# A change to a kernel

A Trainium2 kernel in raw Bass. Each change is traced through the code before it is run; then its result is given, and at the end why.

## The inputs

From the reference program:

~~~python
D_MODEL = 1024
BATCH = 1
SEQ = 256
DEPTH = 2
N_MIXERS = 4
N_HEADS = 8
HEAD_DIM = D_MODEL // N_HEADS
ROPE_THETA = 10000.0
Q_BLOCK = 128
HG_CHUNK = 64
DA_HALF = HEAD_DIM // 2
NSA_GROUPS = 2
NSA_HPG = N_HEADS // NSA_GROUPS
CMP_BLOCK = 32
CMP_STRIDE = 16
SLC_BLOCK = 64
SLC_TOPK = 16
WINDOW = 512
NSA_Q_BLOCK = 64
D_FF = 2816
N_EXPERTS = 8
TOP_K = 2
D_FF_EXPERT = 3584
MOE_BLOCK = 128
LN_EPS = 1e-5
NEG = -1e30
FORCE = 1e9
DEEPNORM_ALPHA = (2 * DEPTH) ** 0.25
DEEPNORM_BETA = (8 * DEPTH) ** -0.25
N_A_LAYERS = DEPTH // 2
N_B_LAYERS = DEPTH - N_A_LAYERS
CONV_WIDTH = 31
N_HEADS_2 = 16
HEAD_DIM_2 = D_MODEL // N_HEADS_2
D_FF_2 = 4 * D_MODEL
D_PLE = 256
EPS = 1e-6
NEG_BIG = -1e30
_drawn_inputs = setup_inputs
def setup_inputs(seed=0):
    out = dict(first_inputs(seed))
    for name, value in second_inputs(seed + 1).items():
        if name != "x":
            out[name + "_2"] = value
    return out
def setup_inputs(seed=0):
    import zlib
    import numpy as np
    out = dict(_drawn_inputs(seed))
    spreads = {}
    factors = {'hg_lb': 8.0,
     'hg_norm_g': 8.0,
     'da_norm_g': 8.0,
     'mix_norm_2': 3.388,
     'conv_b_pw1_2': 8.0,
     'conv_b_dw_2': 4.07,
     'conv_ln_g_2': 3.149,
     'conv_ln_b_2': 8.0,
     'conv_b_pw2_2': 2.697,
     'kv_norm_2': 6.17,
     'ple_norm_2': 8.0}
    for name, (base, spread) in spreads.items():
        noise = np.random.default_rng([zlib.crc32(name.encode()), seed]).standard_normal(out[name].shape)
        drawn = base * np.exp(spread * noise) if base else spread * noise
        out[name] = __import__('jax').numpy.asarray(drawn.astype(out[name].dtype))
    for name, factor in factors.items():
        out[name] = (out[name] * factor).astype(out[name].dtype)
    return out
~~~

## The kernel

This version passes the check below. Parts that the changes do not touch are left out, as marked.

~~~python
import math
from contextlib import ExitStack
import numpy as np
import concourse.bass as bass
from concourse import mybir
P = 128
D = 1024
SEQ = 256
NB = SEQ // P
KT = D // P
NH = 8
DEPTH = 2
W = 512
HALF = W // 2
D_FF, D_FFE, D_FF2 = 2816, 3584, 4096
NE = 8
NH2, HD2 = 16, 64
D_PLE = 256
CONV = 31
LN_EPS, RMS_EPS = 1e-5, 1e-6
ALPHA = (2 * DEPTH) ** 0.25
LAM_INIT = 0.8 - 0.6 * math.exp(-0.3)
NEG = -1e30
RING = 3
RAW = 6
SPLITS = 3
CH = KT * W
MAX_EXTRA = SEQ * 2 // (P + 1)
F32 = mybir.dt.float32
F32R = mybir.dt.float32r
# ... lines 31 to 33 left out
AX = mybir.AxisListType
C_ID, C_AID, C_CAUS = 0, P, 2 * P
# ... lines 36 to 38 left out
C_KEY = C_IOTA + P
C_EVAL = C_KEY + NE
C_ONES = C_EVAL + NE
C_END = C_ONES + P
# ... lines 43 to 72 left out
    return np.repeat(np.eye(NH2, dtype=np.float32)[:, :, None], P, 2)
# ... lines 74 to 76 left out
        self.ready = [0] * RING
        self.chunk_ready = {}
# ... lines 79 to 89 left out
    def use(self, chunk, part, told=None):
# ... lines 91 to 129 left out
def _program(nc, t, ctx):
    def sb(name, shape, dt=F32):
        return ctx.enter_context(nc.sbuf_tensor(name, shape, dt))
    def sem(name):
        return ctx.enter_context(nc.semaphore(name))
    acc = ctx.enter_context(nc.psum_tensor("acc", [P, 4, W], F32))
    up = ctx.enter_context(nc.psum_tensor("up", [P, 2, W], F32))
    tp = ctx.enter_context(nc.psum_tensor("tp", [P, 2, W], F32))
    raw = sb("raw", [P, RAW, CH // 2])
    ring = raw[:, 0:2 * RING, :].rearrange("p (c a) n -> p c (a n)", a=2)
    cst = sb("cst", [P, C_END])
    h = sb("h", [P, NB, D])
    xTh = sb("xTh", [P, KT, SEQ], F32R)
    xTl = sb("xTl", [P, KT, SEQ], F32R)
    big = sb("big", [P, H_END])
    rows = big[:, 0:2 * D]
    stage = sb("stage", [P, 2, W])
    half = sb("half", [P, 2, W])
    spare = sb("spare", [P, 2 * D])
    wh = sb("wh", [P, SPLITS, CH // 2], F32R)
    wl = sb("wl", [P, SPLITS, CH // 2], F32R)
    hTh = sb("hTh", [P, 2, W], F32R)
    hTl = sb("hTl", [P, 2, W], F32R)
    arena = sb("arena", [P, 5, 2 * D])
    cols = sb("cols", [P, 6, KT])
    rowcols = sb("rowcols", [P, 3, KT])
# ... lines 156 to 161 stand in the diff
    ss = sb("ss", [P, NB, NH])
    rs = sb("rs", [P, NB, NH])
    lam = sb("lam", [P, 4 * 64 + 8])
    gn = sb("gn", [P, P])
    att = sb("att", [P, 2, 8])
    rt = sb("rt", [P, 16, NB, NE])
    ex = sb("ex", [P, 8, NE])
    slot = sb("slot", [P, NB, NE + MAX_EXTRA])
    gate = sb("gate", [P, NB, NE + MAX_EXTRA])
    extra = sb("extra", [P, 1 + MAX_EXTRA])
    extra_i = sb("extra_i", [P, 1 + MAX_EXTRA], I32)
    fx = sb("fx", [P, 8, NB, NH2])
    ncT = sb("ncT", [NH2, SEQ])
    bf = sb("bf", [P, NH2])
    ident = cst[:, C_ID:C_ID + P]
    aident = cst[:, C_AID:C_AID + P]
    ones = cst[:, C_ONES:C_ONES + P]
    tri = big[:, H_TRI:H_TRI + P]
    iota = cst[:, C_IOTA:C_IOTA + P]
    causal = cst[:, C_CAUS:C_CAUS + 2 * P]
    accb = acc[:, :, :].rearrange("p (b n) w -> p b (n w)", b=NB)
    lf, qT_, kT_, v_, o_ = (arena[:, i, :] for i in range(5))
    as_tm = lambda a: a.rearrange("p (b n) -> p b n", b=NB)
    as_cm = lambda a: a.rearrange("p (k n) -> p k n", k=KT)
    lf, v, o = as_tm(lf), as_tm(v_), as_tm(o_)
    qT, kT = as_cm(qT_), as_cm(kT_)
    flat = lambda a: a.rearrange("p a b -> p (a b)")
    hg_raw = flat(arena[:, 3:5, :])[:, 0:3 * D].rearrange("p (r n) -> p r n", r=3)
    lb, omlb = spare[:, 0:D], spare[:, D:2 * D]
    HG_SLOT = 7 % RING
    hgA, hgB = (ring[:, HG_SLOT, i * 2 * D:(i + 1) * 2 * D].rearrange("p (i s n) -> p i s n", i=2, s=8) for i in range(2))
    hgS = flat(half[:, :, :]).rearrange("p (s n) -> p s n", s=8)
    hgX = stage[:, 0, 0:P]
    at_s = arena[:, 0, 0:D].rearrange("p (i c n) -> p i c n", i=2, c=2)
    at_p = arena[:, 0, D:2 * D].rearrange("p (i c n) -> p i c n", i=2, c=2)
# ... lines 197 to 213 left out
    def score_banks(n):
        return up if n % 2 == 0 else acc[:, 2:4, :]
    def ring_k(c, n=KT):
        return ring[:, c % RING, :].rearrange("p (k n) -> p k n", k=n)
    def ring_gu(c):
        return ring[:, c % RING, :].rearrange("p (k m n) -> p k m n", k=KT, m=2)
# ... lines 220 to 226 stand in the diff
    T_hgo = pl.take_turns(4)
    c_hgo = pl.new_chunks(2, one(2))
    pl.use_out(c_hgo)
    T_ff = pl.take_turns(4)
    FF_UNITS = D_FF // HALF
# ... lines 232 to 234 left out
    g_ff, t_ff = pl.take_steps([1] * (FF_UNITS * NB))
# ... lines 236 to 240 left out
    T_dao = pl.take_turns(4)
# ... lines 242 to 249 left out
    G, DN = 0, 1
# ... lines 251 to 269 left out
    T_cn = pl.take_turns(4)
    c_pw2 = pl.new_chunks(2, one(2))
    pl.use_out(c_pw2)
    after = []
# ... lines 274 to 290 left out
        d["g_ff"], d["t_ff"] = pl.take_steps([1] * 16)
# ... lines 292 to 300 left out
    def half_ready(eng, m, i, x):
        eng.wait_ge(m["ready"][x % RAW], i * (16 * slot_loads[x % RAW]) + 16 * sum(half_loads[x % RAW:x + 1:RAW]))
    w_ready = [sem(f"w_ready{s}") for s in range(RING)]
    s_hi = sem("s_hi")
    s_lo = sem("s_lo")
# ... lines 306 to 312 stand in the diff
    s_gn = sem("s_gn")
    s_lb = sem("s_lb")
    s_rows = sem("s_rows")
    s_rows_free = sem("s_rows_free")
    s_pe = sem("s_pe")
    s_headrow = sem("s_headrow")
    s_up = sem("s_up")
    s_act = sem("s_act")
    s_st = sem("s_st")
    s_T = sem("s_T")
# ... lines 323 to 327 left out
    d_ch = sem("d_ch")
    a_ch = sem("a_ch")
    s_lbA, s_lbD = sem("s_lbA"), sem("s_lbD")
    hg_m, hg_e, hg_ab, hg_s, hg_sm, hg_o, hg_sq, hg_og = (
        sem(n) for n in ("hg_decay", "hg_exp", "hg_scaled", "hg_scores", "hg_masked", "hg_out", "hg_square", "hg_gated"))
    at_S, at_sm, at_e, at_w, at_T, at_Te, at_O, at_sq, at_og = (
        sem(n) for n in ("at_scores", "at_masked", "at_exp", "at_weights", "at_turned", "at_copied", "at_out",
                         "at_square", "at_kept"))
    s_hn = sem("s_hn")
    s_rl, s_rp, s_ra, s_rd = sem("router_logits"), sem("router_places"), sem("router_act"), sem("router_done")
    moe = [{n: sem(f"{p}{n}") for n in ("picked", "gath", "xg", "turned", "giveT", "up", "act", "st", "T", "Te",
                                        "hi", "lo", "used", "xgh", "Th", "down", "ye", "give", "added")} for p in ("m_", "x_")]
    for m, p_ in zip(moe, ("m_", "x_")):
        m["ready"] = [sem(f"{p_}ready{r}") for r in range(RAW)]
# ... lines 342 to 347 stand in the diff
    def raw_half(q):
        c, part = pl.halves[q]
# ... lines 350 to 376 left out
    def _(sp):
        ld = lambda out, in_, s: sp.dma_start(out, in_).then_inc(s, 16)
        kp = lambda w: w.rearrange("(k p) n -> p k n", p=P)
# ... lines 380 to 382 left out
        def cols_chunk(c, w, col):
            wait_slot(c)
            ld(ring_k(c), kp(w[:, col:col + W]), w_ready[c % RING])
# ... lines 386 to 389 left out
        def rows_chunk(c, w, row, n):
            wait_slot(c)
            ld(ring_k(c, 4)[:, 0:n, :], kp(w[row:row + n * P, :]), w_ready[c % RING])
# ... lines 393 to 399 stand in the diff
            cols_chunk(c_hgo + i, t["hg_w_out"], i * W)
# ... lines 401 to 411 left out
        def expert(m, e, i):
            gw, uw, dw = (t[n][0, bass.ds(e, 1), :, :].rearrange("a k n -> (a k) n")
                          for n in ("moe_w_gate", "moe_w_up", "moe_w_down"))
            for x, (kind, u, part) in enumerate(HALVES):
                sp.wait_ge(m["lo"], i * NHALF + (x + 1))
                dst, ready = raw[:, x % RAW, :], m["ready"][x % RAW]
# ... lines 418 to 458 left out
    SMALL = 0
    @block.gpsimd
    def _(pool):
# ... lines 462 to 469 left out
        def load_rows(*srcs):
            for i, s in enumerate(srcs):
                pool.dma_start(rows[:, i * D:(i + 1) * D], bc(s)).then_inc(s_rows, 16)
        with nc.allow_non_contiguous_dma(reason="small parameters"):
# ... lines 474 to 483 left out
            for k in range(KT):
                small(wdw[:, k, :], t["conv_w_dw_2"][0][:, k * P:(k + 1) * P].rearrange("j p -> p j"))
# ... lines 486 to 498 stand in the diff
            pool.dma_start(cols[:, 5, :], t["ple_norm_2"][1].rearrange("(k p) -> p k", p=P)).then_inc(s_pe, 16)
            pool.wait_ge(s_up, after[1]["g_f"] + NB)
            pool.dma_start(headrow, t["headrow"]).then_inc(s_headrow, 16)
            pool.wait_ge(s_T, after[1]["T_o"] + 4)
            pool.dma_start(pe_tm, t["p_2"][1, 0].rearrange("(b p) n -> p b n", p=P)).then_inc(s_pe, 16)
    @block.scalar
    def _(act):
        f = nc.scalar.activation
        chain = 0
        def link(ins):
            nonlocal chain
            chain += 1
            ins.then_inc(a_ch, 1)
            act.wait_ge(a_ch, chain)
        def copy_turn(t_, out, in_):
            act.wait_ge(s_T, t_ + 1)
            f(out, in_, ACT.Copy).then_inc(s_Te, 1)
        nsplit, last_split = 0, before_moe
        def split(n=1):
            nonlocal nsplit
            for _ in range(n):
                q = nsplit
# ... lines 521 to 527 stand in the diff
                f(wh[:, q % SPLITS, :], raw_half(q), ACT.Copy).then_inc(s_hi, 1)
                nsplit += 1
        def turn_hi(tt, out, in_, **kw):
            act.wait_ge(s_T, tt + 1)
            f(out, in_, ACT.Copy, **kw).then_inc(s_Th, 1)
        def to_channels(t0, gain=None):
# ... lines 534 to 600 left out
        def mlp(g0, ts, gate, width, down_halves):
            for u in range(len(ts) // NB):
                split()
                for b in range(NB):
                    step_act(g0 + NB * u + b, half[:, b, 0:width], up[:, b, 0:width], gate)
                split()
                if u >= 1:
                    split(down_halves)
                for b in range(NB):
                    tt = ts[NB * u + b]
                    turn_hi(tt, hTh[:, b, 0:width], tp[:, tt % 2, 0:width])
        to_channels(T_ff)
        split(2)
        mlp(g_ff, t_ff, ACT.Silu, HALF, 1)
# ... lines 615 to 620 stand in the diff
            split()
# ... lines 622 to 625 left out
        def exps(n, b, base):
            w = P * (b + 1)
            act.wait_ge(at_sm, base + n + 1)
# ... lines 629 to 632 left out
        NA = NH * NB
# ... lines 634 to 650 left out
        layer_norms()
# ... lines 652 to 657 stand in the diff
                if x >= SPLITS:
# ... lines 659 to 663 left out
                f(wh[:, x % SPLITS, :], raw[:, x % RAW, :], ACT.Copy).then_inc(m["hi"], 1)
# ... lines 665 to 809 left out
    def _(dve):
        V = nc.vector
        chain = 0
        def link(ins):
            nonlocal chain
            chain += 1
            ins.then_inc(d_ch, 1)
            dve.wait_ge(d_ch, chain)
# ... lines 818 to 854 left out
        def split(n=1):
            nonlocal nsplit
            for _ in range(n):
                q = nsplit
                if q == last_split:
                    return
                dve.wait_ge(s_hi, q + 1)
                V.tensor_tensor(wl[:, q % SPLITS, :], raw_half(q), wh[:, q % SPLITS, :].bitcast(F32),
                                ALU.subtract).then_inc(s_lo, 1)
                nsplit += 1
# ... lines 865 to 872 left out
        def to_channels(t0, gain=None, src=None):
            for b in range(NB):
                for q in range(2):
                    tt = t0 + 2 * b + q
                    at = slice(4 * q, 4 * q + 4), slice(b * P, (b + 1) * P)
                    lo, hi = xTl[:, at[0], at[1]], xTh[:, at[0], at[1]]
# ... lines 879 to 881 left out
                    else:
                        wait_turn()
                        for k in range(4):
# ... lines 885 to 890 stand in the diff
        e3 = hg_raw
# ... lines 892 to 894 left out
        for r in range(3):
            ins = V.tensor_tensor(e3[:, r, :], e3[:, r, :], lb, ALU.subtract)
        ins.then_inc(s_lbD, 1)
# ... lines 898 to 909 stand in the diff
                hf = half[:, g % 2, :]
                st = stage[:, g % 2, :]
                wait_act()
                stage_free(g, last_turn[g % 2])
                if c in (2, 3):
# ... lines 915 to 920 left out
                    dve.wait_ge(s_lbA, 2 + NB * (c - 2) + b)
                    dve.sem_inc(s_st, 1)
                elif c < 2:
                    V.tensor_copy(st, hf).then_inc(s_st, 1)
                elif c < 6:
                    V.tensor_copy(v[:, b, (c - 4) * W:(c - 3) * W], hf).then_inc(s_st, 1)
                else:
                    V.tensor_tensor(o[:, b, (c - 6) * W:(c - 5) * W].rearrange("p (j n) -> p j n", n=P),
                                    hf.rearrange("p (j n) -> p j n", n=P),
                                    gn[:, :].unsqueeze(1).broadcast_to([P, 4, P]), ALU.mult).then_inc(s_st, 1)
# ... lines 931 to 939 stand in the diff
                dve.wait_ge(s_gn, 16)
        for n in range(NH * NB + 3):
            if n < NH * NB:
                j, b = n // NB, n % NB
                dve.wait_ge(hg_e, n + 1)
                if n == 0:
                    dve.wait_ge(s_Te, T_hgo)
# ... lines 947 to 983 left out
        def mlp(g0, ts, width, off, down_halves):
            for u in range(len(ts) // NB):
                split()
                for b in range(NB):
                    s = NB * u + b
                    wait_act()
                    if u >= 1:
                        dve.wait_ge(s_T, ts[s - NB] + 1)
                    V.tensor_tensor(stage[:, b, 0:width], half[:, b, 0:width], up[:, b, off:off + width],
                                    ALU.mult).then_inc(s_st, 1)
                split()
                if u >= 1:
                    split(down_halves)
                for b in range(NB):
                    turn_lo(hTl[:, b, 0:width], hTh[:, b, 0:width], tp[:, ts[NB * u + b] % 2, 0:width])
# ... lines 999 to 1002 left out
        dve.wait_ge(s_small, SMALL)
# ... lines 1004 to 1008 left out
        dve.sem_inc(s_lbD, 1)
        dve.wait_ge(s_lbA, 1 + 2 * NB + 1)
        link(V.tensor_tensor(lam[:, 258:259], lam[:, 257:258], lam[:, 256:257], ALU.subtract))
        link(V.tensor_scalar(lam[:, 259:260], lam[:, 258:259], -LAM_INIT, None, ALU.add))
# ... lines 1013 to 1018 stand in the diff
        for s in range(12):
# ... lines 1020 to 1024 left out
            if c < 4:
# ... lines 1026 to 1036 left out
                dve.sem_inc(s_st, 1)
            else:
                V.tensor_copy(v[:, b, (c - 4) * W:(c - 3) * W], src).then_inc(s_st, 1)
            if b == NB - 1:
                split()
        NA = NH * NB
        def maxima(n, w):
            link(V.tensor_reduce(att[:, n % 2, 0:2], at_s[:, n % 2, :, 0:w], AX.X, ALU.max, negate=True))
            dve.sem_inc(at_sm, 1)
        for n in range(NA + 3):
            if n < NA:
                b = n % NB
                w = P * (b + 1)
                dve.wait_ge(at_S, n + 1)
                if n >= 2:
                    dve.wait_ge(at_e, n - 1)
                link(V.scalar_tensor_tensor(at_s[:, n % 2, :, 0:w],
                                            score_banks(n)[:, :, 0:w], 0.125,
                                            causal[:, SEQ - w:SEQ].unsqueeze(1).broadcast_to([P, 2, w]), ALU.mult, ALU.add))
                maxima(n, w)
            if 1 <= n <= NA:
                m = n - 1
                w = P * (m % NB + 1)
                dve.wait_ge(at_e, m + 1)
                if m >= 2:
                    dve.wait_ge(at_T, m - 1)
                a = att[:, m % 2, :]
                link(V.reciprocal(a[:, 4:6], a[:, 2:4]))
                link(V.tensor_scalar(a[:, 5:6], a[:, 5:6], nlam, None, ALU.mult))
                st = stage[:, m % 2, 0:w]
                link(V.tensor_scalar(st, at_p[:, m % 2, 0, 0:w], a[:, 4:5], None, ALU.mult))
                link(V.scalar_tensor_tensor(st, at_p[:, m % 2, 1, 0:w], a[:, 5:6], st, ALU.mult, ALU.add))
                dve.sem_inc(at_w, 1)
            if 3 <= n:
                m = n - 3
                j, b = m // NB, m % NB
                dve.wait_ge(at_sq, m + 1)
                V.tensor_tensor(o[:, b, j * P:(j + 1) * P], acc[:, m % 2, 0:P], gn[:, :], ALU.mult).then_inc(at_og, 1)
        dve.wait_ge(at_og, NA)
# ... lines 1076 to 1081 left out
        L, one1, one2, w1, w2, tot, G = (rt[:, i] for i in range(7))
# ... lines 1083 to 1087 left out
        for mx, r, oh, wk, src in ((m1, r1, one1, w1, L), (m2, r2, one2, w2, w1)):
# ... lines 1089 to 1098 left out
        dve.sem_inc(s_ra, 1)
# ... lines 1100 to 1104 left out
        dve.wait_ge(s_rl, 2)
        link(V.tensor_tensor(w2, tot, up[:, 1, 0:NB * NE].rearrange("p (b n) -> p b n", b=NB), ALU.mult))
# ... lines 1107 to 1133 stand in the diff
            for b in range(NB):
                V.tensor_scalar(pick[:, b, :], iota, slot[:, b, bass.ds(i + first, 1)], None, ALU.is_equal)
# ... lines 1136 to 1150 left out
            for s in range(EU + 1):
# ... lines 1152 to 1162 left out
                V.tensor_tensor(stage[:, s % 2, 0:HALF], half[:, s % 2, 0:HALF], up[:, s % 2, HALF:W],
                                ALU.mult).then_inc(m["st"], 1)
# ... lines 1165 to 1167 left out
            for n in range(4):
                dve.wait_ge(m["give"], i * 4 + (n + 1))
                dve.wait_ge(m["added"], i * 4 + 1)
                yb = y[:, n // 2, (n % 2) * W:(n % 2 + 1) * W]
                V.tensor_tensor(yb, yb, acc[:, 2 + n % 2, :], ALU.add).then_inc(m["added"], 1)
# ... lines 1173 to 1182 stand in the diff
                expert(moe[1], j, NE)
            dve.wait_ge(moe[1]["added"], n_extra * 4 + 1)
# ... lines 1185 to 1191 stand in the diff
                    dve.sem_inc(s_nD, 1)
# ... lines 1193 to 1199 left out
        def tap(j, tiles):
            for k in tiles:
                src = uT[:, k, j:j + SEQ]
                if j == 0:
                    ins = V.tensor_scalar(cT[:, k, :], src, wdw[:, k, 0:1], rowcols[:, 0, k:k + 1], ALU.mult, ALU.add)
                else:
# ... lines 1206 to 1211 stand in the diff
        dve.wait_ge(s_rows, nrows[0])
# ... lines 1213 to 1249 left out
        for i, d in enumerate(after):
            if i == 1:
# ... lines 1252 to 1291 left out
                dve.sem_inc(f_D, 1)
                for n in range(NA + 3):
                    if n < NA:
                        j, b = n // NB, n % NB
                        w = P * (b + 1)
                        dve.wait_ge(at_S, NA + n + 1)
                        if n >= 2:
                            dve.wait_ge(at_e, NA + n - 1)
                        for c in range(2):
                            ins = V.scalar_tensor_tensor(at_s[:, n % 2, c, 0:w], score_banks(n)[:, c, 0:w],
                                                         cb[:, b, 2 * j + c:2 * j + c + 1], causal[:, SEQ - w:SEQ],
                                                         ALU.add, ALU.add)
                        link(ins)
                        maxima(n, w)
                    if 3 <= n:
                        m = n - 3
                        j, b = m // NB, m % NB
                        dve.wait_ge(at_O, NA + m + 1)
                        a = fx[:, 6, 0, 2 * (m % 4):2 * (m % 4) + 2]
                        V.tensor_tensor(o[:, b, j * P:(j + 1) * P].rearrange("p (c n) -> p c n", c=2),
                                        acc[:, m % 2, 0:P].rearrange("p (c n) -> p c n", c=2),
                                        a.unsqueeze(2).broadcast_to([P, 2, HD2]), ALU.mult).then_inc(at_og, 1)
                    if 1 <= n <= NA:
                        m = n - 1
                        dve.wait_ge(at_e, NA + m + 1)
                        link(V.reciprocal(fx[:, 6, 0, 2 * (m % 4):2 * (m % 4) + 2], att[:, m % 2, 2:4]))
                        dve.sem_inc(at_w, 1)
                dve.wait_ge(at_og, 2 * NA)
                dve.sem_inc(s_norm, NB)
                to_channels(d["T_o"])
                split(2)
# ... lines 1323 to 1353 left out
    def _(pe):
        mm = nc.tensor.matmul
# ... lines 1356 to 1370 left out
        def split_product(out, x_hi, x_lo, w_hi, w_lo, start, stop):
            mm(out, x_hi, w_hi, start=start, stop=False)
            mm(out, x_hi, w_lo, start=False, stop=False)
            return mm(out, x_lo, w_hi, start=False, stop=stop)
# ... lines 1375 to 1380 left out
        def half_products(out, b, w, part, start=True):
# ... lines 1382 to 1394 left out
        def unit(g0, c, t0, behind=None):
# ... lines 1396 to 1409 left out
            for b in range(NB):
                half_products(up[:, (g0 + b) % 2, :], b, w, 1).then_inc(s_up, 1)
        def project(g0, ts, chunks, t0, nk):
            def behind(c):
                for b in range(NB):
                    s = NB * c + b
                    if s >= 0 and ts[s] is not None:
                        turn_step(g0 + s, ts[s], nk)
# ... lines 1418 to 1429 stand in the diff
                for b in range(NB):
                    if part == 0:
                        xT_ready(b, t0)
                    ins = half_products(acc[:, 2 * b, :], b, w, part, False)
                ins.then_inc(s_used, 1)
            halves = [next_half(4) for _ in range(2)]
            for b in range(NB):
                for part, (q, w) in enumerate(halves):
                    pe.wait_ge(s_lo, q + 1)
                    ins = half_products(acc[:, 2 * b + 1, :], b, w, part, False)
                    if part == 1:
# ... lines 1441 to 1447 stand in the diff
                    pe.wait_ge(s_Te, ts[NB * u + b] + 1)
                for k in range(2):
                    t_ = slice((2 * x + k) * P, (2 * x + k + 1) * P)
                    for n in range(2):
                        c_ = slice(n * W, (n + 1) * W)
                        ins = split_product(acc[:, 2 * b + n, :], hTh[:, b, t_], hTl[:, b, t_], w[0][:, k, c_], w[1][:, k, c_],
                                            False, u == units - 1 and x == down_halves - 1 and k == 1)
                return ins
# ... lines 1456 to 1461 stand in the diff
                        pe.wait_ge(s_lo, q + 1)
                        for b in range(NB):
                            ins = down(u - 1, b, w, x, x == 0)
                        ins.then_inc(s_used, 1)
                if u < units:
                    for b in range(NB):
                        turn_step(g0 + NB * u + b, ts[NB * u + b], tiles)
            halves = [next_half(2) for _ in range(down_halves)]
            for b in range(NB):
                for x, (q, w) in enumerate(halves):
                    pe.wait_ge(s_lo, q + 1)
                    ins = down(units - 1, b, w, x, x == 0)
                    if x == down_halves - 1:
                        ins.then_inc(s_acc, 1)
                    elif b == NB - 1:
                        ins.then_inc(s_used, 1)
# ... lines 1478 to 1483 left out
        for n in range(NH * NB + 2):
# ... lines 1485 to 1509 left out
            if 2 <= n:
# ... lines 1511 to 1517 left out
                for l in range(8):
# ... lines 1519 to 1529 stand in the diff
        def attention(base, scores, turns, outs):
            for n in range(-1, NA + 2):
                if n + 1 < NA:
                    if n >= 1:
                        pe.wait_ge(at_sm, base + n)
                    scores(n + 1, (n + 1) // NB, (n + 1) % NB).then_inc(at_S, 1)
                if 1 <= n <= NA:
                    m = n - 1
                    pe.wait_ge(at_w, base + m + 1)
# ... lines 1539 to 1561 left out
            return ins
# ... lines 1563 to 1578 stand in the diff
        mm(up[:, 1, 0:NE], tri, tot[:, 0, :], start=True, stop=True)
# ... lines 1580 to 1582 left out
        mm(up[:, 1, 2 * NE:3 * NE], ones, tot[:, 1, :], start=False, stop=True).then_inc(s_rl, 1)
        def expert(m, i):
# ... lines 1585 to 1598 left out
            def gate_up(s, part):
                x = gate_half(s, part)
                split_ready(x)
                w_hi, w_lo = (w[:, x % SPLITS, :].rearrange("p (k n) -> p k n", k=4) for w in (wh, wl))
# ... lines 1603 to 1607 left out
            for s in range(EU + 1):
# ... lines 1609 to 1626 left out
                if s >= 1:
# ... lines 1628 to 1630 left out
                    w_hi, w_lo = (w[:, x % SPLITS, :].rearrange("p (k n) -> p k n", k=2) for w in (wh, wl))
# ... lines 1632 to 1671 left out
        for b in range(NB):
            for q in range(2):
                tt = T_cback + 2 * b + q
                turn_bank(tt)
# ... lines 1676 to 1683 stand in the diff
                project(d["g_kv"], d["t_kv"], 4, d["T_q"], 4)
                for b in range(NB):
# ... lines 1686 to 1694 stand in the diff
                pe.wait_ge(f_D, 2)
                pe.wait_ge(s_Te, d["T_o"])
# ... lines 1697 to 1699 left out
                mm(up[:, 0, NH2:2 * NH2], tri, lg[:, 1, :], start=False, stop=True).then_inc(f_C, 1)
# ... lines 1701 to 1720 left out
                def fox_outs(m, j, b):
                    for c in range(2):
                        for kb in range(b + 1):
                            at = (c * (b + 1) + kb) * P
                            ins = mm(acc[:, m % 2, c * HD2:(c + 1) * HD2], half[:, m % 2, at:at + P],
# ... lines 1726 to 1736 stand in the diff
                for b in range(NB):
# ... lines 1738 to 1774 left out
~~~

## The check

Each version is built for the chip and then run in the instruction-level simulator with its race detector on. The run must end, and the outputs must be finite and agree with the reference within bounds. A version can fail by a data race, a semaphore race, a deadlock, NaN or inf, wrong values, a read of memory that it has not written, or a refusal by the build. The simulator fills memory that was never written with NaN and refuses most reads of bytes that still belong to an earlier tile. The race detector takes semaphore waits and drains, with what follows from them, as order. Queue order serves between TensorE's matmuls and transposes, except in the row-tile case below; on another engine it does not order a compute instruction's write after an earlier compute instruction's read, whatever the distance. It also counts as data races, when nothing orders them, two engines on one PSUM bank and 32-partition quadrant, reads included; two matmuls from different row tiles of one tiling mode into one bank and quadrant; and two Pool instructions in which different Q7 cores both read or both write the same 16 partitions, the cores being counted from each operand's start partition. A wait on an engine's compute instruction covers its earlier compute instructions. Most reads of SBUF or PSUM bytes last written under another tensor's name are refused, padding included.

## Change 1, to the kernel above

~~~diff
--- before.py
+++ after.py
@@ -156,6 +156,8 @@
     wdw = sb("wdw", [P, KT, CONV])
     wr = sb("wr", [P, KT, NE])
     wf = sb("wf", [P, KT, NH2])
+    wrh, wrl = (sb(n, [P, KT, NE], F32R) for n in ("wrh", "wrl"))
+    wfh, wfl = (sb(n, [P, KT, NH2], F32R) for n in ("wfh", "wfl"))
     bnd = sb("bnd", [P, 2, 6])
     mv = sb("mv", [P, NB, 2])
     sc = sb("sc", [P, NB, 8])
@@ -220,7 +222,7 @@
     pl = Plan()
     one = lambda n: [1] * n
     T_x = pl.take_turns(4)
-    HG_CHUNKS = list(range(8))
+    HG_CHUNKS = [0, 1, 4, 5, 2, 3, 6, 7]
     c_hg = pl.new_chunks(8, one(8))
     g_hg, t_hg = pl.take_steps([c < 4 for c in HG_CHUNKS for _ in range(NB)])
     pl.use_project([c_hg + i for i in range(8)], g_hg)
@@ -306,7 +308,7 @@
     s_used = sem("s_used")
     s_Th = sem("s_Th")
     s_cst = sem("s_cst")
-    s_lbV = sem("s_lbV")
+    s_first = sem("s_first")
     s_big = sem("s_big")
     s_x = sem("s_x")
     s_small = sem("s_small")
@@ -342,6 +344,10 @@
     cv_dw, cv_n = sem("conv_done"), sem("conv_normed")
     cv_diag, cv_tap, cv_sum = sem("conv_diagonals"), sem("conv_taps"), sem("conv_sums")
     f_L, f_A, f_D, f_C, f_CT, f_ct = (sem(n) for n in ("f_logits", "f_act", "f_vec", "f_sum", "f_sumT", "f_sumT_sb"))
+    s_wh, s_wl = sem("s_wh"), sem("s_wl")
+    s_y = sem("s_y")
+    s_over = sem("s_over")
+    p_ch = sem("p_ch")
     s_xdone = sem("s_xdone")
     s_out = sem("s_out")
     told_by = {"used": s_used, "up": s_up, "acc": s_acc}
@@ -393,7 +399,12 @@
         ld(h[:, :, :], t["x"][0].rearrange("(b p) n -> p b n", p=P), s_x)
         ld(cst[:, :], t["consts"], s_cst)
         for i, c in enumerate(HG_CHUNKS):
-            cols_chunk(c_hg + i, t["hg_w_in"], c * W)
+            if i == 0:
+                for part, ready in enumerate((s_first, w_ready[0])):
+                    ld(ring_k(c_hg)[:, 4 * part:4 * part + 4, :],
+                       kp(t["hg_w_in"][part * (D // 2):(part + 1) * (D // 2), c * W:(c + 1) * W]), ready)
+            else:
+                cols_chunk(c_hg + i, t["hg_w_in"], c * W)
             if i == 2:
                 ld(big[:, :], t["hg_tables"], s_big)
         for i in range(2):
@@ -486,13 +497,46 @@
             pool.wait_ge(hg_o, NH * NB)
             load_rows(t["ln_g"][0, 0], t["ln_b"][0, 0])
             for i, s in enumerate(((t["ln_g"][0, 1], t["ln_b"][0, 1]), (t["ln_g"][1, 0], t["ln_b"][1, 0]),
-                                   (t["ln_g"][1, 1], t["ln_b"][1, 1]),
-                                   (t["conv_b_pw1_2"][0][0:D], t["conv_b_pw1_2"][0][D:2 * D]),
-                                   (t["conv_b_pw2_2"][0], t["final_norm_2"]))):
+                                   (t["ln_g"][1, 1], t["ln_b"][1, 1]))):
                 pool.wait_ge(s_rows_free, i + 1)
                 load_rows(*s)
                 if i == 0:
                     pool.dma_start(gn[:, :], bc(t["da_norm_g"])).then_inc(s_gn, 16)
+            chain = 0
+            def link(ins):
+                nonlocal chain
+                chain += 1
+                ins.then_inc(p_ch, 1)
+                pool.wait_ge(p_ch, chain)
+            def total(out, a):
+                for n in (4, 2):
+                    link(nc.gpsimd.tensor_tensor(a[..., 0:n], a[..., 0:n], a[..., n:2 * n], ALU.add))
+                link(nc.gpsimd.tensor_tensor(out, a[..., 0:1], a[..., 1:2], ALU.add))
+            over, rank = ex[:, 0, :], ex[:, 1, :]
+            w2 = rt[:, 4]
+            pool.wait_ge(s_over, 1)
+            link(nc.gpsimd.tensor_copy(rank, over))
+            for e in range(1, NE):
+                link(nc.gpsimd.tensor_tensor(rank[:, e:e + 1], rank[:, e - 1:e], over[:, e:e + 1], ALU.add))
+            link(nc.gpsimd.tensor_copy(extra[:, 0:1], rank[:, NE - 1:NE]))
+            for j in range(MAX_EXTRA):
+                oh, wk = ex[:, 2, :], rt[:, 12]
+                ohw = oh.unsqueeze(1).broadcast_to([P, NB, NE])
+                link(nc.gpsimd.tensor_scalar(oh, rank, float(j + 1), None, ALU.is_equal))
+                link(nc.gpsimd.tensor_tensor(oh, oh, over, ALU.mult))
+                link(nc.gpsimd.tensor_tensor(ex[:, 3, :], oh, cst[:, C_EVAL:C_EVAL + NE], ALU.mult))
+                total(extra[:, 1 + j:2 + j], ex[:, 3, :])
+                link(nc.gpsimd.tensor_tensor(wk, w2, ohw, ALU.mult))
+                total(slot[:, :, NE + j:NE + j + 1], wk)
+                link(nc.gpsimd.tensor_scalar(slot[:, :, NE + j], slot[:, :, NE + j], -1.0 - P, None, ALU.add))
+                link(nc.gpsimd.tensor_tensor(wk, gate[:, :, 0:NE], ohw, ALU.mult))
+                total(gate[:, :, NE + j:NE + j + 1], wk)
+            link(nc.gpsimd.tensor_copy(extra_i[:, :], extra[:, :]))
+            pool.sem_inc(s_rd, 1)
+            pool.wait_ge(s_rows_free, 4)
+            load_rows(t["conv_b_pw1_2"][0][0:D], t["conv_b_pw1_2"][0][D:2 * D])
+            pool.wait_ge(s_rows_free, 5)
+            load_rows(t["conv_b_pw2_2"][0], t["final_norm_2"])
             pool.wait_ge(s_T, T_cn + 4)
             pool.dma_start(pe_tm, t["p_2"][0, 0].rearrange("(b p) n -> p b n", p=P)).then_inc(s_pe, 16)
             pool.wait_ge(s_norm, N_AFTER[0]["h"] + NB)
@@ -521,7 +565,10 @@
                 if q == last_split:
                     return
                 c, part = pl.halves[q]
-                act.wait_ge(w_ready[c % RING], pl.chunk_ready[c])
+                if q == 0:
+                    act.wait_ge(s_first, 16)
+                else:
+                    act.wait_ge(w_ready[c % RING], pl.chunk_ready[c])
                 if q >= SPLITS and not before_moe <= q < before_moe + SPLITS:
                     told, count = pl.told[q - SPLITS]
                     act.wait_ge(told_by[told], count)
@@ -615,6 +662,8 @@
         layer_norms()
         act.wait_ge(s_lbD, 2 + 2 * NB + 1)
         f(lam[:, 256:258], lam[:, 256:258], ACT.Exp).then_inc(s_lbA, 1)
+        for w, w_hi in ((wr, wrh), (wf, wfh)):
+            f(w_hi[:, :, :], w[:, :, :], ACT.Copy).then_inc(s_wh, 1)
         to_channels(T_da)
         split(1)
         for c in range(6):
@@ -652,6 +701,7 @@
         to_channels(T_moe)
         act.wait_ge(s_ra, 1)
         f(rt[:, 7, :, 0:1], rt[:, 7, :, 0:1], ACT.Sigmoid).then_inc(s_rp, 1)
+        f(y, h[:, :, :], ACT.Copy, scale=ALPHA).then_inc(s_y, 1)
         def expert(m, i):
             def split_half(x):
                 half_ready(act, m, i, x)
@@ -885,6 +935,8 @@
                             ins = V.scalar_tensor_tensor(lo[:, k, :], x[:, k, :], cols[:, gain, 4 * q + k:4 * q + k + 1],
                                                          hi[:, k, :].bitcast(F32), ALU.mult, ALU.subtract)
                         ins.then_inc(s_Te, 1)
+        for m in moe:
+            dve.sem_inc(m["lo"], RAW)
         last_turn = [None, None]
         to_channels(T_x)
         split(2)
@@ -898,12 +950,6 @@
         split(SPLITS - 2)
         for i, c in enumerate(HG_CHUNKS):
             split()
-            if i == 0:
-                dve.wait_ge(s_lbA, 1)
-                link(V.tensor_tensor(lb, e3[:, 0, :], e3[:, 1, :], ALU.add))
-                link(V.tensor_tensor(lb, lb, e3[:, 2, :], ALU.add))
-            elif i == 1:
-                V.reciprocal(omlb[:, W:D], lb[:, W:D]).then_inc(s_lbV, 1)
             for b in range(NB):
                 s = NB * i + b
                 g = g_hg + s
@@ -931,9 +977,14 @@
                 last_turn[g % 2] = t_hg[s] if t_hg[s] is not None else last_turn[g % 2]
             split()
             if i == 0:
-                V.reciprocal(omlb[:, 0:W], lb[:, 0:W]).then_inc(s_lbV, 1)
+                dve.wait_ge(s_lbA, 1)
+                link(V.tensor_tensor(lb, e3[:, 0, :], e3[:, 1, :], ALU.add))
+                link(V.tensor_tensor(lb, lb, e3[:, 2, :], ALU.add))
             elif i == 1:
-                dve.wait_ge(s_lbV, 2)
+                link(V.reciprocal(omlb[:, 0:W], lb[:, 0:W]))
+            elif i == 2:
+                link(V.reciprocal(omlb[:, W:D], lb[:, W:D]))
+            elif i == 3:
                 link(V.tensor_tensor(lb, e3[:, 0, :], omlb, ALU.mult))
                 link(V.tensor_scalar(omlb, lb, -1.0, 1.0, ALU.mult, ALU.add))
                 dve.sem_inc(s_lbD, 1)
@@ -1013,6 +1064,9 @@
         nlam = lam[:, 259:260]
         dve.wait_ge(s_gn, 32)
         link(V.tensor_scalar(gn[:, :], gn[:, :], 1.0 - LAM_INIT, None, ALU.mult))
+        dve.wait_ge(s_wh, 2)
+        for w, w_hi, w_lo in ((wr, wrh, wrl), (wf, wfh, wfl)):
+            V.tensor_tensor(w_lo[:, :, :], w[:, :, :], w_hi[:, :, :].bitcast(F32), ALU.subtract).then_inc(s_wl, 1)
         tmp = flat(half[:, :, :]).rearrange("p (i u n) -> p i u n", i=4, u=8)
         to_channels(T_da)
         split(1)
@@ -1107,27 +1161,8 @@
         link(V.tensor_scalar(slot[:, :, 0:NE], w2, -1.0, None, ALU.add))
         over, rank = ex[:, 0, :], ex[:, 1, :]
         link(V.tensor_scalar(over, up[:, 1, NB * NE:(NB + 1) * NE], float(P), None, ALU.is_gt))
-        link(V.tensor_copy(rank, over))
-        for e in range(1, NE):
-            link(V.tensor_tensor(rank[:, e:e + 1], rank[:, e - 1:e], over[:, e:e + 1], ALU.add))
-        link(V.tensor_copy(extra[:, 0:1], rank[:, NE - 1:NE]))
-        for j in range(MAX_EXTRA):
-            oh, wk = ex[:, 2, :], rt[:, 12]
-            ohw = oh.unsqueeze(1).broadcast_to([P, NB, NE])
-            link(V.tensor_scalar(oh, rank, float(j + 1), None, ALU.is_equal))
-            link(V.tensor_tensor(oh, oh, over, ALU.mult))
-            link(V.tensor_tensor(ex[:, 3, :], oh, cst[:, C_EVAL:C_EVAL + NE], ALU.mult))
-            link(V.tensor_reduce(extra[:, 1 + j:2 + j], ex[:, 3, :], AX.X, ALU.add))
-            link(V.tensor_tensor(wk, w2, ohw, ALU.mult))
-            link(V.tensor_reduce(slot[:, :, NE + j:NE + j + 1], wk, AX.X, ALU.add))
-            link(V.tensor_scalar(slot[:, :, NE + j], slot[:, :, NE + j], -1.0 - P, None, ALU.add))
-            link(V.tensor_tensor(wk, gate[:, :, 0:NE], ohw, ALU.mult))
-            link(V.tensor_reduce(gate[:, :, NE + j:NE + j + 1], wk, AX.X, ALU.add))
-        link(V.tensor_copy(extra_i[:, :], extra[:, :]))
-        for b in range(NB):
-            ins = V.tensor_scalar(y[:, b, :], h[:, b, :], ALPHA, None, ALU.mult)
-        link(ins)
-        dve.sem_inc(s_rd, 1)
+        dve.sem_inc(s_over, 1)
+        dve.wait_ge(s_y, 1)
         def expert(m, i, first):
             dve.wait_ge(m["gath"], i * 2 + 1)
             dve.wait_ge(m["turned"], i + 1)
@@ -1173,10 +1208,10 @@
         for m in moe:
             dve.sem_inc(m["added"], 1)
             dve.sem_inc(m["Te"], 1)
-            dve.sem_inc(m["lo"], RAW)
         with dve.Fori(0, NE) as i:
             expert(moe[0], i, 0)
         dve.wait_ge(moe[0]["added"], 4 * NE + 1)
+        dve.wait_ge(s_rd, 1)
         n_extra = dve.value_load(extra_i[0:1, 0:1], min_val=0, max_val=MAX_EXTRA)
         with dve.If(n_extra > 0):
             with dve.Fori(0, n_extra) as j:
@@ -1185,7 +1220,6 @@
             dve.sem_inc(s_xdone, 1)
         layer_norm(y)
         last_split = len(pl.halves)
-        split(1)
         def rms(dst, src_ready):
             for b in range(NB):
                 if src_ready:
@@ -1206,6 +1240,7 @@
                     ins = V.scalar_tensor_tensor(cT[:, k, :], src, wdw[:, k, j:j + 1], cT[:, k, :], ALU.mult, ALU.add)
             link(ins)
         rms(hn, True)
+        split(1)
         to_channels(T_cv, 0)
         split(2)
         nrows[0] += 32
@@ -1418,12 +1453,11 @@
             for c in range(chunks):
                 unit(g0, c, t0, behind)
             behind(chunks - 1)
-        def residual(scale):
-            for b in range(NB):
+        def residual(scale, blocks=range(NB)):
+            for b in blocks:
                 for n in range(2):
                     mm(acc[:, 2 * b + n, :], scale, h[:, b, n * W:(n + 1) * W], start=True, stop=False)
-        def out_product(t0, scale):
-            residual(scale)
+        def out_product(t0):
             for part in range(2):
                 q, w = next_half(4)
                 pe.wait_ge(s_lo, q + 1)
@@ -1441,7 +1475,7 @@
                         ins.then_inc(s_acc, 1)
                     elif b == NB - 1:
                         ins.then_inc(s_used, 1)
-        def mlp(g0, ts, t0, tiles, down_halves):
+        def mlp(g0, ts, t0, tiles, down_halves, scale):
             units = len(ts) // NB
             def down(u, b, w, x, ready):
                 if ready:
@@ -1456,6 +1490,8 @@
             for u in range(units + 1):
                 if u < units:
                     unit(g0, u, t0)
+                if u == 0:
+                    residual(scale)
                 if 1 <= u < units:
                     for x in range(down_halves):
                         q, w = next_half(2)
@@ -1519,11 +1555,11 @@
                     ins = mm(up[:, m % 2, 0:P], hgS[:, l, :], v[:, b, j * P:(j + 1) * P], start=(l == 0 and b == 0),
                              stop=(l == 7))
                 ins.then_inc(hg_o, 1)
+        residual(aident)
         turn_rows(T_hgo, o, normed(N_HGO))
-        out_product(T_hgo, aident)
+        out_product(T_hgo)
         turn_rows(T_ff, h, normed(N_LN0))
-        residual(aident)
-        mlp(g_ff, t_ff, T_ff, 2, 1)
+        mlp(g_ff, t_ff, T_ff, 2, 1, aident)
         turn_rows(T_da, h, normed(N_LN1))
         project(g_da, t_da, 6, T_da, 4)
         NA = NH * NB
@@ -1563,16 +1599,17 @@
         pe.wait_ge(s_Te, T_dao)
         pe.wait_ge(s_st, g_da + 12)
         attention(0, da_scores, da_turns, da_outs)
+        residual(aident, [1])
         turn_rows(T_dao, o, normed(N_DAO))
-        out_product(T_dao, aident)
+        residual(aident, [0])
+        out_product(T_dao)
         turn_rows(T_moe, h, normed(N_LN2))
-        pe.wait_ge(s_small, SMALL)
+        pe.wait_ge(s_wl, 2)
         for b in range(NB):
             xT_ready(b, T_moe)
             for k in range(KT):
-                for x in (xTh, xTl):
-                    ins = mm(up[:, 0, b * NE:(b + 1) * NE], x[:, k, b * P:(b + 1) * P].bitcast(F32), wr[:, k, :],
-                             start=(k == 0 and x is xTh), stop=(k == KT - 1 and x is xTl))
+                ins = split_product(up[:, 0, b * NE:(b + 1) * NE], xTh[:, k, b * P:(b + 1) * P], xTl[:, k, b * P:(b + 1) * P],
+                                    wrh[:, k, :], wrl[:, k, :], k == 0, k == KT - 1)
         ins.then_inc(s_rl, 1)
         pe.wait_ge(s_ra, 1)
         tot = rt[:, 5]
@@ -1676,8 +1713,9 @@
                 for k in range(4):
                     ins = nc.tensor.transpose(tp[:, tt % 2, k * P:(k + 1) * P], cT[:, 4 * q + k, b * P:(b + 1) * P], ident)
                 ins.then_inc(s_T, 1)
+        residual(ident)
         turn_rows(T_cn, ctm, normed(N_CB))
-        out_product(T_cn, ident)
+        out_product(T_cn)
         for i, d in enumerate(after):
             if i == 1:
                 turn_rows(d["T_q"], o, normed(N_AFTER[i]["q"]))
@@ -1686,9 +1724,8 @@
                     g = d["g_f"] + b
                     pe.wait_ge(s_st, g - 1)
                     for k in range(KT):
-                        for x in (xTh, xTl):
-                            ins = mm(up[:, g % 2, 0:NH2], x[:, k, b * P:(b + 1) * P].bitcast(F32), wf[:, k, :],
-                                     start=(k == 0 and x is xTh), stop=(k == KT - 1 and x is xTl))
+                        ins = split_product(up[:, g % 2, 0:NH2], xTh[:, k, b * P:(b + 1) * P], xTl[:, k, b * P:(b + 1) * P],
+                                            wfh[:, k, :], wfl[:, k, :], k == 0, k == KT - 1)
                     ins.then_inc(s_up, 1)
                 turn_rows(d["T_q2"], o, lambda b: None)
                 project(d["g_q"], d["t_q"], 2, d["T_q2"], 4)
@@ -1726,11 +1763,12 @@
                                      v[:, kb, (2 * j + c) * HD2:(2 * j + c + 1) * HD2], start=(kb == 0), stop=(kb == b))
                     return ins
                 attention(NA, fox_scores, fox_turns, fox_outs)
+                residual(ident, [1])
                 turn_rows(d["T_o"], o, normed(N_AFTER[i]["o"]))
-                out_product(d["T_o"], ident)
+                residual(ident, [0])
+                out_product(d["T_o"])
             turn_rows(d["T_f"], o, normed(N_AFTER[i]["f"]))
-            residual(ident)
-            mlp(d["g_ff"], d["t_ff"], d["T_f"], 4, 2)
+            mlp(d["g_ff"], d["t_ff"], d["T_f"], 4, 2, ident)
             pe.wait_ge(s_pe, 16 if i == 0 else 48)
             turn_bank(d["T_p"])
             for k in range(2):
~~~

### Trace

1. The hunks in order.
   - Tiles `wrh, wrl, wfh, wfl` are added, 192 columns or 768 bytes per partition.
   - `HG_CHUNKS` becomes 0,1,4,5,2,3,6,7.
   - `s_lbV` becomes `s_first`; `s_wh, s_wl, s_y, s_over, p_ch` are new.
   - SP loads chunk 0 in two parts.
   - Pool takes over the overflow work on `ex`, `rt`, `slot`, `gate`, `extra`.
   - ACT waits on `s_first` for q = 0, copies `wr`/`wf` to their high parts, and writes `y`.
   - DVE raises `m["lo"]` by RAW at its start, and the `lb`/`omlb` arithmetic is spread over i = 0..3.
   - DVE makes the low parts, signals `s_over`, waits `s_y` and `s_rd`, and moves one `split(1)`.
   - PE moves the `residual` calls (acc banks 0..3) and uses `split_product` for the router and the forget logits.

2. Chunk 0. Part 0 loads rows 0..511 with `s_first`, and part 1 the rest with `w_ready[0]`, each adding 16. ACT waits `s_first` 16 at q = 0. At q = 1 it waits `w_ready[0]` at the old count, since chunk 0 still adds 16 there. DVE splits only after `s_hi`. The counts agree.

3. Router weights. Does ACT read `wr` before it lands? DVE runs `dve.wait_ge(s_small, SMALL)` and later `dve.sem_inc(s_lbD, 1)`; ACT waits `s_lbD` at 2 + 2*NB + 1 = 7. The pre-softmax increments are 1 + 1 + 4, so the seventh is this one. `wrl` and `wfl` follow `s_wh` 2, and PE waits `s_wl` 2. Each new name is written before it is read.

4. Pool work. `over`, `w2` (`rt[:, 4]`, matching the unpack) and `gate` are linked on DVE before `s_over`. Each Pool instruction waits on `p_ch`, so consecutive Q7 work is ordered. `total` folds 8 to 4 to 2 to 1. All operands are SBUF starting at partition 0, so no PSUM operand reaches Pool. The extra columns at NE + j are disjoint from the slot columns 0..7 read in the main loop, and DVE loads `extra_i` after `s_rd` 1. Could row loads deadlock? Loads at free counts 1..3 precede the MoE; counts 4 and 5 come after `s_rd`. The third free belongs to the norm before routing, so there is no cycle.

5. `y`. ACT writes it after `s_ra`, and DVE waits `s_y` before the experts. The address of `y` is in left-out lines. The read of `h` follows the T_moe turns.

6. PE residuals. After attention, `residual(.., [1])` writes banks 2 and 3. The last odd score there is n = 15; DVE's linked read of it precedes `at_w` for m = 15, which PE awaited. Blocks [0] wait for `turn_rows` behind the norm signal, after DVE's `at_og` wait. In `mlp`, unit 0 uses `up`, so moving `residual` behind it keeps bank starts before the first `down`.

7. `dve.sem_inc(m["lo"], RAW)` now occurs before T_x. SP's `sp.wait_ge(m["lo"], i * NHALF + (x + 1))` for i = 0, x = 0..5 therefore passes at once, and `raw` slots 0..5 are the `ring`. Is there another guard against overwriting chunks still to be split? The call site lies in left-out lines, so this stays an open risk and cannot carry the verdict.

8. The chunk order. `hg_raw = flat(arena[:, 3:5, :])[:, 0:3 * D]`, so `e3[:, 0, :]` is `arena[:, 3, 0:1024]`. And `v_` is `arena[:, 3, :]`, viewed `(b n)`, so `v[:, 0, 0:1024]` is the same bytes. In which order are they used now?
   - i = 0 (c = 0): the sums of `e3` into `lb`, linked.
   - i = 1 (c = 1): reciprocal of columns 0:512, linked.
   - i = 2 (c = 4): `V.tensor_copy(v[:, b, (c - 4) * W:(c - 3) * W], hf)` writes `v[:, 0, 0:512]`, over `e3[:, 0, 0:512]`; then a linked reciprocal.
   - i = 3 (c = 5): step 6 (b = 0) writes `v[:, 0, 512:1024]`, over `e3[:, 0, 512:1024]`; step 7 writes block 1. Then `link(V.tensor_tensor(lb, e3[:, 0, :], omlb, ALU.mult))` reads all of `e3[:, 0, :]`.

   In the old order c = 2, 3 came before 4, 5, and the multiply ran at i = 1, before any `v` write. Now the multiply reads value projections instead of the exponentials.

9. Is the step-6 write even ordered before that read? Its signal is `s_st`. DVE's last `d_ch` wait is at i = 2, before step 6. After step 6 DVE waits for ACT's step 7, whose half buffer needs at most step 5's `s_st`; block 0 and 1 alternate. The closing `split()` is q = 3 + 7 = 10. It waits `s_hi` 11, and ACT's q = 10 needs what `pl.told[7]` names, the consumption of chunk position 3 by PE; with `half_products(...).then_inc(s_up, 1)` that is a PE product of steps 6 and 7, which precedes DVE's copies. A v chunk has no turn that would carry `s_st` back. No printed wait covers the step-6 copy.

10. The Trainium skill's VectorE page says that DRAIN does not make a same-engine read-after-write safe, and asks for a semaphore; it also reports that one intervening DVE op removed the staleness on the chip. That observation is not a wait, and the check counts waits and drains as order. The kernel itself waits on its own `at_og` and `added` for such pairs.

11. Weighing. The overlap of `v` and `e3` is certain on every schedule. It gives wrong `lb` values at the least, and the pair in columns 512:1024 is an unordered write and read that the detector meets long before outputs are compared. The early `lo` credit points to a race too, depending on unseen lines. The forecast is a data race in the first layer, with wrong values as the alternative if the detector accepts the distance.

Verdict before the run: it fails with a data race (chance of passing: 6 in 100).

### Result

The version failed with a data race.

~~~text
RaceCondition: Single-core race (core 0)
READ(arena) without proper synchronization with prior op WRITE(arena) which is DVE instruction #30, but this READ is only synchronized with DVE instructions through #28.
Prior Instruction I-3671 : DVE TensorCopy wait:S[s_T]>=7 out=[dt.float32@arena_set+6656:[[10240, 128], [1, 512]]] in=[dt.float32@half_set:[[1024, 128], [1, 512]]]  update:S[s_st]++1
Current Instruction I-3677 : DVE TensorTensor out=[dt.float32@spare_set:[[2048, 128], [1, 1024]]] in=[dt.float32@arena_set+6144:[[10240, 128], [1, 1024]], dt.float32@spare_set+1024:[[2048, 128], [1, 1024]]] op=AluOpType.mult  update:S[d_ch]++1
~~~

## Trying a fix

Steps 8 and 9 found this: I-3671 is the step-6 copy at arena 6656, columns 512:1024 of `e3[:, 0, :]`; I-3677 is the i = 3 multiply reading from 6144. Multiplying each half before its overwrite suffices; another wait would keep wrong values.

~~~diff
--- before.py
+++ after.py
@@ -983,8 +983,9 @@
             elif i == 1:
                 link(V.reciprocal(omlb[:, 0:W], lb[:, 0:W]))
+                link(V.tensor_tensor(lb[:, 0:W], e3[:, 0, 0:W], omlb[:, 0:W], ALU.mult))
             elif i == 2:
                 link(V.reciprocal(omlb[:, W:D], lb[:, W:D]))
+                link(V.tensor_tensor(lb[:, W:D], e3[:, 0, W:D], omlb[:, W:D], ALU.mult))
             elif i == 3:
-                link(V.tensor_tensor(lb, e3[:, 0, :], omlb, ALU.mult))
                 link(V.tensor_scalar(omlb, lb, -1.0, 1.0, ALU.mult, ALU.add))
                 dve.sem_inc(s_lbD, 1)
~~~

Chunk 4 overwrites columns 0:512 only at i = 2 and chunk 5 columns 512:1024 only at i = 3, so each linked half product now reads intact exponentials. `s_lbD` keeps its count and comes before chunks 2 and 3. No space is added. The main risk is a fault hidden so far: the early `lo` credit, whose guard is likely in left-out SP lines, or a moved `residual` or `y` write. These leave the odds moderately good. Chance of passing: 66 in 100.

The patched version passed the check.

The run confirms that multiplying by halves removes the race and that the outputs agree; it was not run on a chip. The patch cures the fault. It keeps the other parts of the change, and adds one linked DVE multiply. Doing both reciprocals and the whole multiply at i = 1 would be another place to mend, with less spreading. The forecast's guard for the early `lo` credit is a guess at left-out lines.

## Why change 1 failed

Deciding rule, from the check's description: waits and drains count as order, and DVE queue order does not cover a read after a write. In the kernel before the change the multiply ran at i = 1 and c = 4 at i = 4, so no `v` write came between.

A chip is harmed regardless of timing: in program order both halves already hold value projections, so `lb` is wrong.

The trace in hindsight. Steps 8 and 9 decided it, and both hold: the address overlap, and the absence of a wait for the step-6 copy.

Step 1 is false: "192 columns or 768 bytes". The four tiles are 2 × 64 + 2 × 128 = 384 columns, 1536 bytes.

Step 7's doubt about the early `m["lo"]` credit was left open on unseen lines, and step 11 carried it on. The patched version leaves that credit in place and passes, so the check met no race there; which lines guard it is not printed. The address of `y` in step 5 and the `s_lbD` count in step 3 also rest partly on left-out lines.

To carry over. When a change reorders the steps of a loop or delays a computation past some of them, recompute the column range of each aliased view and check that its last read still precedes the first write under the other name, and that a wait or drain orders the two where queue order does not serve.
